# A change to a kernel

A Trainium2 kernel in Tile for eight cores. Each change is traced through the code before it is run; then its result is given, and at the end why.

## The inputs

From the reference program:

~~~python
D_MODEL = 1024
BATCH = 1
SEQ = 1024
DEPTH = 1
HEAD_DIM = 64
MIX_WIDTH = D_MODEL
A_HEADS = (MIX_WIDTH // 2) // HEAD_DIM
A_KV_HEADS = 2
A_GROUP = A_HEADS // A_KV_HEADS
B_HEADS = (MIX_WIDTH // 2) // HEAD_DIM
WINDOW = 128
BLOCK = 128
D_FF = 4 * D_MODEL
EPS = 1e-6
A_Q_W = A_HEADS * HEAD_DIM
A_KV_W = A_KV_HEADS * HEAD_DIM
B_W = B_HEADS * HEAD_DIM
IN_SPLITS = tuple(np.cumsum([A_Q_W, A_KV_W, A_KV_W, B_W, B_W, B_W]).tolist())
IN_WIDTH = A_Q_W + 2 * A_KV_W + 3 * B_W + B_HEADS
kernel_name = "hybrid_swa_sinks_fox_sqrelu"
_drawn_inputs = setup_float32
def setup_float32(seed: int = 0) -> dict:
    key = jax.random.key(0)
    ks = jax.random.split(key, 14)
    f32 = jnp.float32
    x = jax.random.normal(ks[0], (BATCH, SEQ, D_MODEL), f32)
    attn_norm_g = 1.0 + 0.02 * jax.random.normal(ks[1], (D_MODEL,), f32)
    w_in = jax.random.normal(ks[2], (D_MODEL, IN_WIDTH), f32) * D_MODEL ** -0.5
    b_forget = 2.0 + 0.5 * jax.random.normal(ks[3], (B_HEADS,), f32)
    q_norm_a = 1.0 + 0.02 * jax.random.normal(ks[4], (HEAD_DIM,), f32)
    k_norm_a = 1.0 + 0.02 * jax.random.normal(ks[5], (HEAD_DIM,), f32)
    sink_logits = 0.5 * jax.random.normal(ks[6], (A_HEADS,), f32)
    q_norm_b = 1.0 + 0.02 * jax.random.normal(ks[7], (HEAD_DIM,), f32)
    k_norm_b = 1.0 + 0.02 * jax.random.normal(ks[8], (HEAD_DIM,), f32)
    w_out = jax.random.normal(ks[9], (MIX_WIDTH, D_MODEL), f32) * MIX_WIDTH ** -0.5
    mlp_norm_g = 1.0 + 0.02 * jax.random.normal(ks[10], (D_MODEL,), f32)
    w_up = jax.random.normal(ks[11], (D_MODEL, D_FF), f32) * D_MODEL ** -0.5
    w_down = jax.random.normal(ks[12], (D_FF, D_MODEL), f32) * D_FF ** -0.5
    return {"x": x, "attn_norm_g": attn_norm_g, "w_in": w_in, "b_forget": b_forget,
            "q_norm_a": q_norm_a, "k_norm_a": k_norm_a, "sink_logits": sink_logits,
            "q_norm_b": q_norm_b, "k_norm_b": k_norm_b, "w_out": w_out,
            "mlp_norm_g": mlp_norm_g, "w_up": w_up, "w_down": w_down}
def setup_float32(seed=0):
    import zlib
    import numpy as np
    out = dict(_drawn_inputs(seed))
    spreads = {}
    factors = {'attn_norm_g': 4.898,
     'q_norm_a': 8.0,
     'k_norm_a': 8.0,
     'q_norm_b': 8.0,
     'k_norm_b': 8.0,
     'mlp_norm_g': 8.97,
     'sink_logits': 8.0}
    for name, (base, spread) in spreads.items():
        noise = np.random.default_rng([zlib.crc32(name.encode()), seed]).standard_normal(out[name].shape)
        drawn = base * np.exp(spread * noise) if base else spread * noise
        out[name] = __import__('jax').numpy.asarray(drawn.astype(out[name].dtype))
    for name, factor in factors.items():
        out[name] = (out[name] * factor).astype(out[name].dtype)
    return out
def setup_inputs():
    return {k: jnp.asarray(v).astype(jnp.bfloat16) for k, v in setup_float32(0).items()}
~~~

## The kernel

This version passes the check below.

~~~python
import ml_dtypes
import numpy as np
import concourse.bass as bass
import concourse.tile as tile
from concourse import mybir
from concourse.kernels.custom_comms.operand import DstId, get_peer_info, remote_transfer
from concourse.libnrt import PhysicalAddress, logical_to_physical_core_id
F32 = mybir.dt.float32
BF = mybir.dt.bfloat16
FP = mybir.dt.float16
ALU = mybir.AluOpType
ACT = mybir.ActivationFunctionType
AX = mybir.AxisListType
P = 128
NB = 8
GROUPS = [list(range(8))]
TG = [(0, 3), (3, 8)]
NEG = -1.0e30
EPS = 1e-6
MANUAL = {mybir.EngineType.PE, mybir.EngineType.Activation, mybir.EngineType.DVE, mybir.EngineType.Pool}
def input_shard_spec():
    return {}
def core_on_chip(arm, r):
    lg = arm.logical - arm.logical % 8 + r
    return PhysicalAddress.from_phys(logical_to_physical_core_id(lg, arm.node_id_4), node_id=arm.node_id_4)
def split_mask(mask):
    bits = [1 << b for b in range(16) if mask >> b & 1]
    n = len(bits) // 8
    return [sum(bits[g * n : (g + 1) * n]) for g in range(8)]
def tables():
    q = np.arange(P)[:, None]
    k = np.arange(P)[None, :]
    ident = np.eye(P, dtype=np.float32)
    causal = np.where(k <= q, 0.0, NEG).astype(np.float32)
    tri = (q <= k).astype(np.float32)
    ones = np.ones((P, P), np.float32)
    cst = np.concatenate([ident, causal, causal.T, tri, ones], 1)
    ab = np.zeros((8, P, 4 * P), np.float32)
    for h in range(8):
        s = 2.0 ** -(h + 1)
        diag = np.where(k <= q, -s * (q - k), NEG)
        prev = np.where(k > q, -s * (q + P - k), NEG)
        ab[h] = np.concatenate([prev, diag, prev.T, diag.T], 1)
    return cst.astype(ml_dtypes.bfloat16), ab.astype(ml_dtypes.bfloat16)
def kernel(tc, ins, outs):
    nc = tc.nc
    pid_s = nc.sync.partition_id()
    pid_g = nc.gpsimd.partition_id()
    pid_a = nc.scalar.partition_id()
    cst_np, ab_np = tables()
    cst_d = nc.inline_tensor(cst_np, name="cst_tab")
    ab_d = nc.inline_tensor(ab_np, name="ab_tab")
    x = ins["x"][0]
    w_in = ins["w_in"].rearrange("(c p) e -> p c e", p=P)
    w_out = ins["w_out"]
    w_up = ins["w_up"].rearrange("(c p) e -> p c e", p=P)
    w_down = ins["w_down"].rearrange("(c p) e -> p c e", p=P)
    out = outs[0][0]
    nc.scalar.preload_act_table_set("natural_log_exp_and_others")
    from contextlib import ExitStack
    with ExitStack() as st:
        cp = st.enter_context(tc.sbuf_pool(name="const", bufs=1))
        wp = st.enter_context(tc.sbuf_pool(name="wts", bufs=1))
        sp = st.enter_context(tc.sbuf_pool(name="work", bufs=2))
        ps = st.enter_context(tc.psum_pool(name="ps", bufs=1))
        xlo = wp.tile([P, 4, 1024], BF, name="xlo", tag="xlo")
        xhi = wp.tile([P, 4, 1024], BF, name="xhi", tag="wd1_2")
        xT = [(xlo if i < 4 else xhi)[:, i % 4, :].rearrange("p (c t) -> p c t", c=8) for i in range(NB)]
        sqs = [wp.tile([P, 4, 1024], BF, name=f"sqs{k}", tag=f"wd1_{k}") for k in range(2)]
        x0 = cp.tile([P, 1024], BF, name="x0")
        cst = cp.tile([P, 5 * P], BF, name="cst")
        wraw = wp.tile([P, 8, 512], BF, name="wraw", tag="wd1_3")
        g1r = cp.tile([8, P], BF, name="g1r")
        nc.sync.dma_start(out=x0[:], in_=x[0:P, :])
        nc.scalar.dma_start(out=cst[:, 0:P], in_=cst_d[:, 0:P])
        nc.scalar.dma_start(out=g1r[:], in_=ins["attn_norm_g"].rearrange("(c p) -> c p", p=P))
        wslot = wraw[:, :, 0:384].rearrange("p c (g u e) -> p c g u e", g=3, u=2)
        def wload(eng, pid, c0, g, u):
            col = (768 + 512 * g + pid * 64) if u == 0 else (pid * 64 if g == 0 else 384 + 128 * g + (pid // 4) * 64)
            cs = slice(c0, c0 + 4)
            eng.dma_start(out=wslot[:, cs, g, u, :], in_=w_in[:, cs, bass.ds(col, 64)])
        for c0, g in ((0, 0), (0, 1), (4, 0), (4, 1), (4, 2)):
            wload(nc.sync, pid_s, c0, g, 0)
        for c0, g in ((0, 0), (0, 1), (4, 0), (4, 1)):
            wload(nc.scalar, pid_a, c0, g, 1)
        wload(nc.gpsimd, pid_g, 0, 2, 0)
        wload(nc.gpsimd, pid_g, 0, 2, 1)
        nc.gpsimd.dma_start(out=wraw[:, :, 384:385], in_=w_in[:, :, bass.ds(2304 + pid_g, 1)])
        wload(nc.gpsimd, pid_g, 4, 2, 1)
        nc.sync.dma_start_transpose(out=xT[1], in_=x[P : 2 * P, :])
        sb = cp.tile([P, 2], BF, name="sb")
        for o, n in enumerate(("sink_logits", "b_forget")):
            nc.sync.dma_start(
                out=sb[:, o : o + 1],
                in_=ins[n][bass.ds(pid_s, 1)].rearrange("(o f) -> o f", o=1).broadcast_to([P, 1]),
            )
        gq = cp.tile([P, 4, 64], BF, name="gq")
        for o, n in enumerate(("q_norm_b", "q_norm_a", "k_norm_b", "k_norm_a")):
            nc.gpsimd.dma_start(
                out=gq[:, o, :], in_=ins[n].rearrange("(o f) -> o f", o=1).broadcast_to([P, 64])
            )
        nc.sync.dma_start_transpose(out=xT[2], in_=x[2 * P : 3 * P, :])
        nc.sync.dma_start(out=cst[:, P:], in_=cst_d[:, P:])
        abm = cp.tile([P, 4 * P], BF, name="abm")
        nc.sync.dma_start(out=abm[:], in_=ab_d[bass.ds(pid_s, 1), :, :].rearrange("o p f -> (o p) f"))
        g2r = cp.tile([8, P], BF, name="g2r")
        wo = wp.tile([P, 8, 1024], BF, name="wo")
        def load_wo(j):
            for z in range(2):
                nc.sync.dma_start(
                    out=wo[64 * z : 64 * z + 64, 2 * j : 2 * j + 2, :],
                    in_=w_out[z * 512 + j * 128 : z * 512 + (j + 1) * 128, :].rearrange("(r p) e -> p r e", p=64),
                )
        for i in range(3, NB):
            nc.sync.dma_start_transpose(out=xT[i], in_=x[i * P : (i + 1) * P, :])
            if i >= 4:
                load_wo(i - 4)
        nc.sync.dma_start(out=g2r[:], in_=ins["mlp_norm_g"].rearrange("(c p) -> c p", p=P))
        xown = cp.tile([P, 1024], BF, name="xown")
        nc.sync.dma_start(
            out=xown[:],
            in_=x.rearrange("(i r a) d -> r i a d", i=8, r=8)[bass.ds(pid_s, 1)].rearrange("o i a d -> (o i) a d"),
        )
        wu = [wp.tile([P, 8, 512], BF, name=f"wu{j}", tag=f"wu{j}") for j in range(8)]
        for j in range(8):
            n = 2 if j < 3 else 1
            for c in range(0, 8, n):
                nc.sync.dma_start(
                    out=wu[j][:, c : c + n, :], in_=w_up[:, c : c + n, j * 512 : (j + 1) * 512]
                )
        wd = [[wp.tile([P, 8, 512], BF, name=f"wd{h}_{j}", tag=f"wd{h}_{j}") for j in range(4)] for h in range(2)]
        def load_wd(h):
            for j in range(4):
                for c in range(8):
                    nc.sync.dma_start(
                        out=wd[h][j][:, c : c + 1, :],
                        in_=w_down[:, j * 8 + c : j * 8 + c + 1, h * 512 : (h + 1) * 512],
                    )
        load_wd(0)
        man = tc.manual_schedule(engines=MANUAL)
        st.enter_context(man)
        epsb = cp.tile([P, 1], F32, name="epsb")
        nc.vector.memset(epsb[:], EPS)
        onesb = cp.tile([P, 1], BF, name="onesb")
        nc.vector.memset(onesb[:], 1.0)
        qkT = cp.tile([P, 4, 1024], FP, name="qkT")
        vab = cp.tile([P, NB, 2, 65], BF, name="vab")
        nc.vector.memset(vab[:, :, :, 64:65], 1.0)
        tsrc = [cp.tile([P, 4, P], FP, name=f"tsrc{i}") for i in range(3)]
        maug = [cp.tile([P, 2, P], FP, name=f"maug{i}") for i in range(2)]
        es = [cp.tile([P, 2], F32, name=f"es{i}") for i in range(2)]
        for i in range(3):
            nc.vector.memset(tsrc[i][:], 0.0)
            nc.vector.memset(tsrc[i][:, 2:4, 64:65], 64.0)
            nc.vector.memset(tsrc[i][:, 0:1, 65:67], 64.0)
        for i in range(2):
            nc.vector.memset(maug[i][:], 0.0)
            nc.vector.memset(es[i][:], 0.0)
        spsum = cp.tile([P, 1], F32, name="spsum")
        nc.vector.memset(spsum[:], 0.0)
        idb = cst[:, 0:P]
        idf = cp.tile([P, P], FP, name="idf")
        nc.vector.tensor_copy(idf[:], idb)
        g1f = cp.tile([P, 8], F32, name="g1f")
        g1p = ps.tile([P, 8], BF, name="g1p", tag="tq")
        nc.tensor.transpose(g1p[:], g1r[:], idb[0:8, 0:8])
        nc.vector.tensor_copy(g1f[:], g1p[:])
        win = cp.tile([P, 8, 385], FP, name="win", tag="win")
        def scale_win(cs):
            for c in cs:
                if c % 4 < 3:
                    nc.vector.tensor_scalar(
                        out=win[:, c, :], in0=wraw[:, c, 0:385], scalar1=g1f[:, c : c + 1], scalar2=None, op0=ALU.mult
                    )
                else:
                    nc.scalar.activation(
                        out=win[:, c, :], in_=wraw[:, c, 0:385], func=ACT.Copy, scale=g1f[:, c : c + 1]
                    )
        recv = [cp.tile([16 * (b - a), 8, P], BF, name=f"recv{g}") for g, (a, b) in enumerate(TG)]
        S = {}
        R = {}
        def T0():
            tp = ps.tile([P, 8, P], BF, name="tp", tag="tp")
            for c in range(8):
                nc.tensor.transpose(tp[:, c, :], x0[:, c * P : (c + 1) * P], idb)
            warm = ps.tile([P, 4, P], BF, name="warm", tag="tq")
            for k in range(40):
                nc.tensor.transpose(warm[:, k % 4, :], idb, idb)
            nc.vector.tensor_copy(xT[0], tp[:])
        def Tsq(i):
            R["sqx", i] = sqx = sqs[i // 4][:, i % 4, :].rearrange("p (c t) -> p c t", c=8)
            (nc.vector if i < 6 else nc.gpsimd).tensor_tensor(out=sqx, in0=xT[i], in1=xT[i], op=ALU.mult)
        def J(i, lo=0, hi=8):
            if lo == 0:
                S[i] = dict(pj=ps.tile([P, 512], F32, name="pj", tag="tp" if i % 2 else "pj"))
            pj = S[i]["pj"]
            for c in range(lo, hi):
                nc.tensor.matmul(pj[:, 0:385], xT[i][:, c, :], win[:, c, :], start=(c == 0), stop=(c == 7))
            if hi == 8:
                sqx = R["sqx", i]
                for c in range(8):
                    nc.tensor.matmul(pj[:, 385:386], sqx[:, c, :], onesb[:], start=(c == 0), stop=(c == 7))
        def N1(i):
            b = S[i]
            b["pjs"] = pj = sp.tile([P, 386], F32, name="pjs")
            nc.scalar.copy(pj[:], b["pj"][:, 0:386])
        def N1b(i):
            b = S[i]
            pj = b["pjs"]
            b["r"] = r = sp.tile([P, 1], F32, name="r")
            nc.scalar.activation(out=r[:], in_=pj[:, 385:386], func=ACT.Ln, scale=1.0 / 1024, bias=epsb[:])
            yield
            b["sq"] = sq = sp.tile([P, 256], F32, name="sq")
            nc.scalar.activation(out=sq[:], in_=pj[:, 0:256], func=ACT.Square)
            yield
            nc.scalar.activation(out=r[:], in_=r[:], func=ACT.Exp, scale=-0.5)
            b["pg"] = pg = sp.tile([P, 256], F32, name="pg")
            nc.gpsimd.tensor_tensor(out=pg[:], in0=pj[:, 0:256], in1=gain[:], op=ALU.mult)
            if i < 4 or i == 7:
                VB(i)
            yield
        def VB(i):
            nc.gpsimd.tensor_scalar(
                out=vab[:, i, :, 0:64], in0=S[i]["pjs"][:, 256:384].rearrange("p (g d) -> p g d", g=2),
                scalar1=S[i]["r"][:], scalar2=None, op0=ALU.mult,
            )
        def A1(i):
            b = S[i]
            b["z"] = z = sp.tile([P, 1], F32, name="z")
            nc.scalar.activation(
                out=z[:], in_=b["pjs"][:, 384:385], func=ACT.Identity, scale=b["r"][:], bias=R["sbf"][:, 1:2]
            )
            yield
            b["a"] = a = sp.tile([P, 1], F32, name="a")
            nc.scalar.activation(out=a[:], in_=z[:], func=ACT.Abs)
            yield
            nc.scalar.activation(out=a[:], in_=a[:], func=ACT.Exp, scale=-1.0)
            yield
            nc.scalar.activation(out=a[:], in_=a[:], func=ACT.Ln, bias=1.0)
        def N2(i):
            b = S[i]
            pj = b["pjs"]
            b["v"] = v = sp.tile([P, 1], F32, name="v")
            nc.vector.tensor_scalar(
                out=v[:], in0=pj[:, 385:386], scalar1=64 * EPS / 1024, scalar2=64 * EPS * EPS,
                op0=ALU.mult, op1=ALU.add,
            )
            yield
            b["rs"] = rs = sp.tile([P, 4], F32, name="rs")
            nc.vector.tensor_reduce(
                out=rs[:], in_=b["sq"][:].rearrange("p (g d) -> p g d", g=4), axis=AX.X, op=ALU.add
            )
        def N3(i):
            b = S[i]
            rs = b["rs"]
            nc.scalar.activation(out=rs[:], in_=rs[:], func=ACT.Ln, bias=b["v"][:])
            nc.scalar.activation(out=rs[:], in_=rs[:], func=ACT.Exp, scale=-0.5)
        def TS(i):
            b = S[i]
            rs = b["rs"]
            nc.vector.tensor_tensor(
                out=tsrc[i % 3][:, :, 0:64],
                in0=b["pg"][:].rearrange("p (g d) -> p g d", g=4),
                in1=rs[:].unsqueeze(2).broadcast_to([P, 4, 64]),
                op=ALU.mult,
            )
        def N5(i):
            b = S[i]
            spl = sp.tile([P, 1], F32, name="spl")
            nc.vector.scalar_tensor_tensor(
                out=spl[:], in0=b["z"][:], scalar=0.0, in1=b["a"][:], op0=ALU.min, op1=ALU.subtract
            )
            yield
            hl = R["hl", i]
            nc.vector.tensor_copy(hl[:, 0:1], spl[:])
            yield
            nc.vector.tensor_tensor(out=hl[:, 1:2], in0=spl[:], in1=hl[:, 0:1], op=ALU.subtract)
            R["spl"] = spl
        def H(i):
            if i < NB - 1:
                spl = R["spl"]
                nc.gpsimd.tensor_tensor(out=spsum[:], in0=spsum[:], in1=spl[:], op=ALU.add)
                R["hl", i + 1] = h2 = sp.tile([P, 4], FP, name="hl", bufs=3)
                nc.gpsimd.tensor_copy(h2[:, 2:3], spsum[:])
                nc.gpsimd.tensor_tensor(out=h2[:, 3:4], in0=spsum[:], in1=h2[:, 2:3], op=ALU.subtract)
        def C(i, own=True):
            hl = R["hl", i]
            R["c1"] = c1 = S[i]["pj"][:, 400:401] if own else R["acc"][:, 130 + i % 2 : 131 + i % 2]
            nc.tensor.matmul(c1, tri, hl[:, 0:1], start=True, stop=False)
            nc.tensor.matmul(c1, tri, hl[:, 1:2], start=False, stop=(i == 0))
            if i > 0:
                nc.tensor.matmul(c1, ones, hl[:, 2:3], start=False, stop=False)
                nc.tensor.matmul(c1, ones, hl[:, 3:4], start=False, stop=True)
        def CE(i):
            c1 = R["c1"]
            ts = tsrc[i % 3]
            nc.vector.tensor_scalar(
                out=ts[:, 2, 65:66], in0=c1, scalar1=-1.0 / 64, scalar2=None, op0=ALU.mult
            )
            yield
            nc.vector.scalar_tensor_tensor(
                out=ts[:, 2, 66:67], in0=c1, scalar=-1.0 / 64, in1=ts[:, 2, 65:66], op0=ALU.mult, op1=ALU.subtract
            )
        def Q(i):
            ts = tsrc[i % 3]
            S[i]["tq"] = tq = ps.tile([P, 4, P], FP, name="tq", tag="tq")
            for s in range(4):
                nc.tensor.transpose(tq[:, s, :], ts[:, s, :], idf[:])
        def QE(i):
            nc.vector.tensor_copy(qkT[0:67, :, i * P : (i + 1) * P], S[i]["tq"][0:67, :, :])
        def chunks(i):
            lo = 0 if i > 0 else 1
            blks = [("A", s) for s in range(lo, 2)] + [("B", j) for j in range(i + 1)]
            return [blks[a : a + 4] for a in range(0, len(blks), 4)], lo
        def S1(i):
            t0 = slice(i * P, (i + 1) * P)
            chs, lo = chunks(i)
            S[i]["s1"] = []
            for ci, ch in enumerate(chs):
                s = ps.tile([P, 512], F32, name="s", tag="s", bufs=4)
                nA = sum(1 for t, _ in ch if t == "A")
                bl = [j for t, j in ch if t == "B"]
                if nA:
                    a0 = (i - 1 + lo) * P
                    nc.tensor.matmul(s[:, 0 : nA * P], idb, abm[:, lo * P : 2 * P], start=True, stop=False)
                    nc.tensor.matmul(
                        s[:, 0 : nA * P], qkT[0:67, 1, t0], qkT[0:67, 3, a0 : (i + 1) * P], start=False, stop=True
                    )
                if bl:
                    b0, b1 = bl[0], bl[-1]
                    has_d = b1 == i
                    nc.tensor.matmul(
                        s[:, nA * P : (nA + len(bl)) * P], qkT[0:67, 0, t0], qkT[0:67, 2, b0 * P : (b1 + 1) * P],
                        start=True, stop=not has_d,
                    )
                    if has_d:
                        e = nA + len(bl)
                        nc.tensor.matmul(
                            s[:, (e - 1) * P : e * P], idb, cmask[:, 0:P], start=False, stop=True
                        )
                S[i]["s1"].append((s, nA, len(bl)))
        def MAX(i):
            S[i]["mx"] = mx = sp.tile([P, 4], F32, name="mx")
            nb = 0
            for s, nA, nB in S[i]["s1"]:
                if nA == nB:
                    nc.vector.reduce_max(
                        mx[:, 0:2], s[:, 0 : (nA + nB) * P].rearrange("p (g f) -> p g f", g=2), axis=AX.X
                    )
                    nb += 1
                else:
                    if nA:
                        nc.vector.reduce_max(mx[:, 0:1], s[:, 0 : nA * P], axis=AX.X)
                    if nB:
                        nb += 1
                        nc.vector.reduce_max(mx[:, nb : nb + 1], s[:, nA * P : (nA + nB) * P], axis=AX.X)
                S[i]["nb"] = nb
                yield
        def MX(i):
            mx, nb = S[i]["mx"], S[i]["nb"]
            mg = maug[i % 2]
            if nb > 1:
                nc.vector.reduce_max(mx[:, 1:2], mx[:, 1 : nb + 1], axis=AX.X)
            yield
            nc.vector.tensor_scalar(
                out=mg[:, 1, 64:65], in0=mx[:, 0:1], scalar1=R["sbf"][:, 0:1], scalar2=-1.0 / 64, op0=ALU.max, op1=ALU.mult
            )
            yield
            nc.vector.tensor_scalar(
                out=mg[:, 0, 64:65], in0=mx[:, 1:2], scalar1=-1.0 / 64, scalar2=None, op0=ALU.mult
            )
        def ES(i):
            nc.scalar.activation(
                out=es[i % 2][:, 0:1], in_=maug[i % 2][:, 1, 64:65], func=ACT.Exp, scale=64.0, bias=R["sbf"][:, 0:1]
            )
        def M(i, tag="s", bufs=4):
            tm = ps.tile([P, 2, P], FP, name="tm", tag=tag, bufs=bufs)
            for s in range(2):
                nc.tensor.transpose(tm[:, s, :], maug[i % 2][:, s, :], idf[:])
            nc.scalar.copy(qkT[64:65, 0:2, i * P : (i + 1) * P], tm[64:65, :, :])
        def S2(i):
            t0 = slice(i * P, (i + 1) * P)
            chs, lo = chunks(i)
            S[i]["p"] = {}
            S[i]["s2"] = []
            for ci, ch in enumerate(chs):
                if i == 5 and ci == 1:
                    s = ps.tile([P, 4, P], F32, name="s2", tag="acc")
                else:
                    s = ps.tile([P, 4, P], F32, name="s2", tag="s", bufs=4)
                for b, (t, j) in enumerate(ch):
                    if t == "A":
                        kb = i - 1 + j
                        nc.tensor.matmul(
                            s[:, b, :], idb, abm[:, (2 + j) * P : (3 + j) * P], start=True, stop=False
                        )
                        nc.tensor.matmul(
                            s[:, b, :], qkT[0:67, 3, kb * P : (kb + 1) * P], qkT[0:67, 1, t0], start=False, stop=True
                        )
                    else:
                        nc.tensor.matmul(
                            s[:, b, :], qkT[0:67, 2, j * P : (j + 1) * P], qkT[0:67, 0, t0], start=True, stop=(j < i)
                        )
                        if j == i:
                            nc.tensor.matmul(s[:, b, :], idb, cmask[:, P : 2 * P], start=False, stop=True)
                S[i]["s2"].append((s, ch))
        def EXs(i):
            for ci in range(len(S[i]["s2"])):
                EX(i, ci)
                yield
        def EX(i, ci):
            s, ch = S[i]["s2"][ci]
            p = sp.tile([P, 4, P], BF, name="p", bufs=5)
            nc.scalar.activation(out=p[:, 0 : len(ch), :], in_=s[:, 0 : len(ch), :], func=ACT.Exp)
            for b, tj in enumerate(ch):
                S[i]["p"][tj] = p[:, b, :]
        def PV(i):
            lo = 0 if i > 0 else 1
            pt = S[i]["p"]
            S[i]["acc"] = acc = R["acc"][:, 0:130].rearrange("p (g d) -> p g d", g=2)
            for s in range(lo, 2):
                nc.tensor.matmul(acc[:, 0, :], pt["A", s], vab[:, i - 1 + s, 1, :], start=(s == lo), stop=(s == 1))
            for j in range(i + 1):
                nc.tensor.matmul(acc[:, 1, :], pt["B", j], vab[:, j, 0, :], start=(j == 0), stop=(j == i))
        def PN(i):
            acc = S[i]["acc"]
            den = sp.tile([P, 2], F32, name="den")
            nc.vector.tensor_tensor(out=den[:], in0=acc[:, :, 64], in1=es[i % 2][:], op=ALU.add)
            yield
            nc.vector.reciprocal(den[:], den[:])
            yield
            mix = sp.tile([P, 2, 64], BF, name="mix", bufs=8)
            nc.vector.tensor_tensor(
                out=mix[:], in0=acc[:, :, 0:64], in1=den[:].unsqueeze(2).broadcast_to([P, 2, 64]), op=ALU.mult
            )
            S[i] = dict(mix=mix)
        def OPT(g):
            n = 16 * (TG[g][1] - TG[g][0])
            rT = ps.tile([P, 8, n], BF, name="rT", tag="tq")
            for r in range(8):
                nc.tensor.transpose(rT[:, r, :], recv[g][:, r, :], idb[0:n, 0:n])
            mT = sp.tile([P, 8, n], BF, name=f"mT{g}", tag="mT")
            yield
            if g == 0:
                nc.scalar.copy(mT[:], rT[:])
            else:
                nc.vector.tensor_copy(mT[:], rT[:])
            R["mT", g] = mT
            yield
        def OP(g, z, parts, tag, bufs=1, evac=True, mid=False):
            mT = R["mT", g]
            hs = slice(TG[g][0] * 16, TG[g][1] * 16)
            nt = hs.stop - hs.start
            n = 8 // parts
            po = ps.tile([P, n, nt], F32, name="po", tag=tag, bufs=bufs)
            cs = slice(z * n, z * n + n)
            for c in range(n):
                w = slice((z * n + c) * P, (z * n + c + 1) * P)
                nc.tensor.matmul(po[:, c, :], xown[:, w], idb[:, hs], start=True, stop=False)
                for r in range(8):
                    nc.tensor.matmul(po[:, c, :], wo[:, r, w], mT[:, r, :], start=False, stop=(r == 7))
                if mid and 2 * c + 2 == n:
                    yield
            if not evac:
                yield
            nc.vector.tensor_tensor(
                out=R["hT"][:, cs, hs], in0=po[:], in1=R["g2f"][:, cs].unsqueeze(2).broadcast_to([P, n, nt]),
                op=ALU.mult,
            )
            yield
            nc.scalar.copy(R["x1T"][:, cs, hs], po[:])
            nc.scalar.activation(out=R["sqT"][:, cs, hs], in_=po[:], func=ACT.Square)
        def U(g, j, tag, pool=False, bufs=1):
            hs = slice(TG[g][0] * 16, TG[g][1] * 16)
            nt = hs.stop - hs.start
            pu = ps.tile([P, 4, nt], F32, name="pu", tag=tag, bufs=bufs)
            for f in range(4):
                for c in range(8):
                    nc.tensor.matmul(
                        pu[:, f, :], wu[j][:, c, f * P : (f + 1) * P], R["hT"][:, c, hs],
                        start=(c == 0), stop=(c == 7),
                    )
                if f < 3:
                    yield
            rl = sp.tile([P, 4, nt], F32, name="rl", tag="rl", bufs=2)
            nc.scalar.activation(out=rl[:], in_=pu[:], func=ACT.Relu)
            hd = R["hid"][:, j, :, hs]
            if pool:
                nc.gpsimd.tensor_tensor(out=hd, in0=rl[:], in1=rl[:], op=ALU.mult)
            else:
                nc.vector.scalar_tensor_tensor(
                    out=hd, in0=pu[:], scalar=0.0, in1=rl[:], op0=ALU.max, op1=ALU.mult
                )
            yield
        def X1a(h):
            if h == 0:
                R["xt"] = ps.tile([P, 8, P], BF, name="xt", tag="tq")
                R["ssp"] = ps.tile([P, 512], F32, name="ssp", tag="acc")
            for c in range(4 * h, 4 * h + 4):
                nc.tensor.transpose(R["xt"][:, c, :], R["x1T"][:, c, :], idb)
            for c in range(4 * h, 4 * h + 4):
                nc.tensor.matmul(R["ssp"][:, 0:1], R["sqT"][:, c, :], onesb[:], start=(c == 0), stop=(c == 7))
        def X1():
            R["tail"] = tail = wp.tile([P, 8, 1024], BF, name="tail", tag="wo")
            nc.vector.tensor_copy(tail[:, 0, :], R["xt"][:].rearrange("p c d -> p (c d)"))
            r2 = sp.tile([P, 1], F32, name="r2")
            nc.vector.tensor_scalar(
                out=r2[:], in0=R["ssp"][:, 0:1], scalar1=1.0 / 1024, scalar2=EPS, op0=ALU.mult, op1=ALU.add
            )
            nc.vector.reciprocal(r2[:], r2[:])
            R["r2"] = r2
        def send(i):
            mix = S[i]["mix"]
            g = next(k for k, (a, b) in enumerate(TG) if a <= i < b)
            a, b = TG[g]
            cc = R["cc"]
            incs[g] += cc.remote_dma_broadcast_einops(
                recv[g][16 * (i - a) : 16 * (i - a) + 16, :, :],
                mix[:].rearrange("p g d -> p (g d)"),
                remote_sem=cc.sems[g],
                rearrange="R (S a) f -> S a R f",
            )
        def arrive(g):
            cc = R["cc"]
            cc.wait_inc(cc.sems[g], incs[g], acquire=[recv[g][:]])
        def weave(*gens):
            gens = [g for g in gens if g is not None]
            while gens:
                gens = [g for g in gens if next(g, gens) is None]
        utags = ["tp", "acc", "tp", "tq", "tp", "s", "acc", "pj"]
        def U0(j):
            tag = utags[j] if j < 8 else ("tp", "pj")[j % 2]
            return U(j // 8, j % 8, tag, pool=j < 3, bufs=4 if tag == "s" else 1)
        if True:
            with ExitStack() as est:
                incs = [0, 0]
                T0()
                Tsq(0)
                scale_win(range(8))
                cmask = cst[:, P : 3 * P]
                tro = cp.tile([P, 2 * P], FP, name="tro")
                tri = tro[:, 0:P]
                ones = tro[:, P : 2 * P]
                R["sbf"] = sbf = cp.tile([P, 2], F32, name="sbf")
                g2f = cp.tile([P, 8], F32, name="g2f")
                gain = cp.tile([P, 256], F32, name="gain")
                nc.gpsimd.memset(gain[:, 128:256], 1.0)
                nc.gpsimd.tensor_tensor(
                    out=gain[:, 0:128].rearrange("p (g d) -> p g d", g=2),
                    in0=gq[:, 0:2, :], in1=gq[:, 2:4, :], op=ALU.mult,
                )
                nc.gpsimd.tensor_scalar(
                    out=gain[:, 0:128], in0=gain[:, 0:128], scalar1=8.0, scalar2=None, op0=ALU.mult
                )
                def banks(tag="acc"):
                    R["acc"] = ps.tile([P, 512], F32, name="acc", tag=tag)
                def quarters():
                    for j in range(16):
                        yield from U0(j)
                fq = quarters()
                def fill(n):
                    for _ in range(n):
                        next(fq)
                R["hl", 0] = sp.tile([P, 4], FP, name="hl", bufs=3)
                ok = lambda i: 0 <= i < NB
                banks()
                J(0)
                Tsq(1)
                nc.vector.tensor_copy(sbf[:], sb[:])
                nc.vector.tensor_copy(tro[:], cst[:, 3 * P : 5 * P])
                N1(0)
                weave(N1b(0))
                J(1)
                a0 = A1(0)
                next(a0)
                N1(1)
                weave(a0, N1b(1))
                weave(N2(0))
                Tsq(2)
                J(2)
                N3(0)
                weave(N5(0))
                H(0)
                TS(0)
                C(0, False)
                weave(CE(0))
                weave(A1(1))
                weave(N2(1))
                J(3, 0, 4)
                Tsq(3)
                Q(0)
                QE(0)
                N1(2)
                N3(1)
                weave(N5(1))
                H(1)
                TS(1)
                C(1, False)
                weave(CE(1))
                weave(N1b(2))
                S1(0)
                weave(MAX(0))
                Tsq(4)
                weave(A1(2))
                weave(MX(0), N2(2))
                Tsq(5)
                for s in range(3, NB):
                    if s == 4:
                        cc = R["cc"] = est.enter_context(
                            tc.collective(replica_groups=GROUPS, shared_outs=[r[:] for r in recv], sems=2)
                        )
                    if ok(s - 2):
                        Q(s - 2)
                        QE(s - 2)
                    if 3 <= s < 5:
                        Tsq(s + 3)
                    N3(s - 1)
                    pn = 4 < s < 8
                    weave(N5(s - 1), PN(s - 5) if pn else None)
                    if pn:
                        send(s - 5)
                    H(s - 1)
                    if s > 4:
                        VB(s - 1)
                    if ok(s - 3):
                        ES(s - 3)
                    if ok(s - 1):
                        TS(s - 1)
                    banks()
                    J(s, 4 if s == 3 else 0)
                    if ok(s - 3):
                        M(s - 3)
                    if ok(s - 1):
                        C(s - 1, s > 3)
                        weave(CE(s - 1))
                    N1(s)
                    weave(N1b(s))
                    if ok(s - 2):
                        S1(s - 2)
                        mx = MAX(s - 2)
                        if s == 7:
                            Q(6)
                            next(mx)
                            QE(6)
                        weave(mx)
                    if ok(s - 3):
                        S2(s - 3)
                    weave(A1(s), EXs(s - 3) if ok(s - 3) else None)
                    weave(MX(s - 2) if ok(s - 2) else None, N2(s))
                    if s == 4:
                        g2p = ps.tile([P, 8], BF, name="g2p", tag="s", bufs=4)
                        nc.tensor.transpose(g2p[:], g2r[:], idb[0:8, 0:8])
                        nc.vector.tensor_copy(g2f[:], g2p[:])
                    if ok(s - 4):
                        PV(s - 4)
                load_wd(1)
                mid = cp.tile([P, 3, 1024], BF, name="mid", tag="win")
                R["hT"] = mid[:, 0, :].rearrange("p (c t) -> p c t", c=8)
                R["x1T"] = mid[:, 1, :].rearrange("p (c t) -> p c t", c=8)
                R["sqT"] = mid[:, 2, :].rearrange("p (c t) -> p c t", c=8)
                R["hid"] = wp.tile([P, 8, 4, P], BF, name="hid", tag="xlo")
                R["g2f"] = g2f
                S1(6)
                arrive(0)
                op0 = OPT(0)
                next(op0)
                N3(7)
                M(5, "tp", 1)
                banks("pj")
                PV(4)
                weave(N5(7), PN(3))
                send(3)
                ES(5)
                next(op0)
                TS(7)
                C(7, False)
                weave(CE(7))
                m6 = MAX(6)
                next(m6)
                S2(5)
                weave(EXs(5))
                Q(7)
                QE(7)
                next(m6)
                oa = OP(0, 0, 2, "tp", evac=False)
                next(oa)
                weave(m6)
                S1(7)
                weave(MX(6))
                next(oa)
                ob = OP(0, 1, 2, "s", 4, evac=False, mid=True)
                next(ob)
                M(6, "tq", 1)
                next(ob)
                m7 = MAX(7)
                next(m7)
                banks("acc")
                PV(5)
                next(m7)
                S2(6)
                next(m7)
                next(ob)
                weave(PN(4), MX(7))
                send(4)
                weave(oa, EXs(6))
                ES(6)
                fill(4)
                weave(PN(5))
                send(5)
                M(7, "tq", 1)
                ES(7)
                banks("pj")
                PV(6)
                fill(2)
                S2(7)
                weave(EXs(7))
                weave(PN(6))
                send(6)
                fill(6)
                banks("pj")
                PV(7)
                weave(PN(7))
                send(7)
                arrive(1)
                weave(ob)
                fill(14)
                weave(OPT(1))
                fill(4)
                weave(OP(1, 0, 2, "s", 4))
                weave(OP(1, 1, 2, "s", 4))
                fill(2)
                X1a(0)
                for j in range(8):
                    fill(4)
                    if j == 1:
                        X1a(1)
                        X1()
            tail = R["tail"]
            every = [wp.tile([P, 2, 8, 256], BF, name=f"every{h}", tag=f"wu{h}") for h in range(2)]
            for e in every:
                nc.gpsimd.memset(e[:], 0.0)
            with tc.collective(replica_groups=GROUPS, shared_outs=[e[:] for e in every], sems=4) as c2:
                for q in range(4):
                    yq = tail[:, 1, q * 256 : (q + 1) * 256]
                    parts = [(0, 256)] if q < 3 else [(0, 128), (128, 256)]
                    for a, b in parts:
                        pd = ps.tile([P, 512], F32, name="pd", tag="s", bufs=4)
                        for fb in range(32):
                            nc.tensor.matmul(
                                pd[:, a:b],
                                R["hid"][:, fb // 4, fb % 4, :],
                                wd[q // 2][fb // 8][:, fb % 8, (q % 2) * 256 + a : (q % 2) * 256 + b],
                                start=(fb == 0), stop=(fb == 31),
                            )
                        nc.vector.scalar_tensor_tensor(
                            out=yq[:, a:b], in0=pd[:, a:b], scalar=R["r2"][:],
                            in1=tail[:, 0, q * 256 + a : q * 256 + b], op0=ALU.mult, op1=ALU.add,
                        )
                    ev = every[q // 2][:, q % 2]
                    for arm in tc.SwitchCoreId([mybir.EngineType.Pool]):
                        rank = arm.logical % 8
                        base = core_on_chip(arm, 0)
                        peer = get_peer_info(arm.pa, base)
                        masks = split_mask(peer.peer_dma_mask)
                        c2.remote_dma_fused([
                            remote_transfer(
                                dst_ids=[DstId(rid=peer.peer_routing_id, pnc=peer.peer_pid)],
                                dma_engine_mask=masks[i],
                                remote_sem=c2.sems[q].sem,
                                src=yq[16 * i : 16 * i + 16, :],
                                dst=ev[16 * rank : 16 * rank + 16, i, :],
                            )
                            for i in range(8)
                        ])
                        if rank == 0:
                            n = 0
                            for r in range(8):
                                n += bin(get_peer_info(core_on_chip(arm, r), base).peer_dma_mask).count("1")
                            c2.wait_inc(c2.sems[q], n, acquire=[ev])
        ov = out.rearrange("(i p) d -> p i d", i=8)
        for q in range(4):
            nc.sync.dma_start(out=ov[:, :, q * 256 : (q + 1) * 256], in_=every[q // 2][:, q % 2])
~~~

## The check

Each version is built for the chip and then run in the instruction-level simulator with its race detector on. The run must end, and the outputs must be finite and agree with the reference within bounds. A version can fail by a data race, a semaphore race, a deadlock, NaN or inf, wrong values, a read of memory that it has not written, or a refusal by the build. The simulator fills memory that was never written with NaN and refuses most reads of bytes that still belong to an earlier tile. Tile gives a tile its slot at its first write; tiles of one tag take their slots in the order in which the code first writes them, while other ready work may be reordered; a deadlock over slots is found when the kernel is built. The race detector takes semaphore waits and drains, with what follows from them, as order. Queue order serves between TensorE's matmuls and transposes, except in the row-tile case below; on another engine it does not order a compute instruction's write after an earlier compute instruction's read, whatever the distance. It also counts as data races, when nothing orders them, two engines on one PSUM bank and 32-partition quadrant, reads included; two matmuls from different row tiles of one tiling mode into one bank and quadrant; and two Pool instructions in which different Q7 cores both read or both write the same 16 partitions, the cores being counted from each operand's start partition. A wait on an engine's compute instruction covers its earlier compute instructions. Most reads of SBUF or PSUM bytes last written under another tensor's name are refused, padding included.

## Change 1, to the kernel above

~~~diff
--- before.py
+++ after.py
@@ -189,7 +189,7 @@
             nc.vector.tensor_copy(xT[0], tp[:])
         def Tsq(i):
             R["sqx", i] = sqx = sqs[i // 4][:, i % 4, :].rearrange("p (c t) -> p c t", c=8)
-            (nc.vector if i < 6 else nc.gpsimd).tensor_tensor(out=sqx, in0=xT[i], in1=xT[i], op=ALU.mult)
+            (nc.vector if i < 5 else nc.gpsimd).tensor_tensor(out=sqx, in0=xT[i], in1=xT[i], op=ALU.mult)
         def J(i, lo=0, hi=8):
             if lo == 0:
                 S[i] = dict(pj=ps.tile([P, 512], F32, name="pj", tag="tp" if i % 2 else "pj"))
@@ -563,6 +563,7 @@
                         next(fq)
                 R["hl", 0] = sp.tile([P, 4], FP, name="hl", bufs=3)
                 ok = lambda i: 0 <= i < NB
+                ahead = {3: 4, 4: 6, 5: 4, 6: 2, 7: 0, 8: 0}
                 banks()
                 J(0)
                 Tsq(1)
@@ -577,6 +578,7 @@
                 weave(a0, N1b(1))
                 weave(N2(0))
                 Tsq(2)
+                Tsq(3)
                 J(2)
                 N3(0)
                 weave(N5(0))
@@ -586,8 +588,8 @@
                 weave(CE(0))
                 weave(A1(1))
                 weave(N2(1))
-                J(3, 0, 4)
-                Tsq(3)
+                J(3, 0, ahead[3])
+                Tsq(4)
                 Q(0)
                 QE(0)
                 N1(2)
@@ -600,7 +602,6 @@
                 weave(N1b(2))
                 S1(0)
                 weave(MAX(0))
-                Tsq(4)
                 weave(A1(2))
                 weave(MX(0), N2(2))
                 Tsq(5)
@@ -612,8 +613,8 @@
                     if ok(s - 2):
                         Q(s - 2)
                         QE(s - 2)
-                    if 3 <= s < 5:
-                        Tsq(s + 3)
+                    if 3 < s < 6:
+                        Tsq(s + 2)
                     N3(s - 1)
                     pn = 4 < s < 8
                     weave(N5(s - 1), PN(s - 5) if pn else None)
@@ -627,9 +628,11 @@
                     if ok(s - 1):
                         TS(s - 1)
                     banks()
-                    J(s, 4 if s == 3 else 0)
+                    J(s, ahead[s])
                     if ok(s - 3):
                         M(s - 3)
+                    if ahead[s + 1]:
+                        J(s + 1, 0, ahead[s + 1])
                     if ok(s - 1):
                         C(s - 1, s > 3)
                         weave(CE(s - 1))
~~~

### Trace

1. Hunks in the diff's order.
- `Tsq`: index 5 moves from `nc.vector` to `nc.gpsimd`; touches `sqs[1]` (tag `wd1_1`) and `xT[5]`.
- New dict `ahead = {3: 4, 4: 6, 5: 4, 6: 2, 7: 0, 8: 0}`, plain Python.
- `Tsq(3)` is issued before `J(2)`.
- `J(3, 0, 4)` becomes `J(3, 0, ahead[3])`; `Tsq(4)` stands where `Tsq(3)` stood.
- The old `Tsq(4)` after `MAX(0)` goes.
- In the loop, `Tsq(s + 3)` for s = 3, 4 becomes `Tsq(s + 2)` for s = 4, 5.
- `J(s, 4 if s == 3 else 0)` becomes `J(s, ahead[s])`, and a new `J(s + 1, 0, ahead[s + 1])` stands between `M(s - 3)` and `C(s - 1, s > 3)`; PSUM tags `tp` and `pj`, one buffer each.

2. Is `tensor_tensor` legal on Pool for index 5? The operands are `sqx` and `xT[5]`, both bf16 in SBUF, and the op is a multiply. The Trainium skill's GPSIMD page forbids PSUM, and none is touched. Both operands start at partition 0 and span 128, so core k serves partitions 16k to 16k+15 for input and output alike. No core reads what a different core wrote here. Legal.

3. Is every square written before it is read? `J` reads `R["sqx", i]` only under `if hi == 8`. `Tsq(3)` comes before `J(2)`; the part with `hi == 8` for 3 is `J(3, 4)` at s = 3. `Tsq(4)` and `Tsq(5)` stand before the loop; `J(4, 6)` ends at s = 4 and `J(5, 4)` at s = 5. `Tsq(6)` is issued at s = 4 and read by `J(6, 2)` at s = 6; `Tsq(7)` at s = 5, read by `J(7, 0)` at s = 7. All eight are written exactly once, under the same tile names.
The squares read `xT[i]`, whose DMAs are issued near the top of the kernel, so the input also has a writer under that name. `xT[4]` to `xT[7]` are slices of `xhi`, and `load_wd(1)`, which reuses tags `wd1_1` and `wd1_2`, still comes after the loop.

4. Do the contraction ranges add up to eight chunks? J(3): 0–4 before the loop, 4–8 at s = 3. J(4): 0–6 at s = 3, 6–8 at s = 4. J(5): 0–4 at s = 4, 4–8 at s = 5. J(6): 0–2 at s = 5, 2–8 at s = 6. J(7): `ahead[7]` is 0, so the new call at s = 6 is skipped and `J(7, 0)` at s = 7 makes the tile and runs 0–8. At s = 7, `ahead[8]` is 0, also skipped. Each chunk occurs once, `start` only at c = 0, `stop` only at c = 7. A call with `lo > 0` finds `S[i]["pj"]` from the earlier call. `PN` replaces `S[s - 5]`, never `S[s + 1]`. The sums are complete.

5. Which PSUM slots do the early projections take? `tag="tp" if i % 2 else "pj"` with the pool's `bufs=1`: indices 3, 5, 7 share the one `tp` slot and 2, 4, 6 the one `pj` slot. An early `J(s + 1)` therefore needs the slot of `pj` number s − 1. Question: is every access to `pj` number s − 1 written before `J(s + 1, 0, ...)`?
- s = 3: `J(4, 0, 6)` wants `pj`, last held by number 2. `N1(2)` copied it out before the loop. The following `C(2, s > 3)` is `C(2, False)`, so `c1` is a column of `R["acc"]`, not of `pj` number 2. The slot can be released; this trip runs.
- s = 4: `J(4, 6)` finishes in `pj`, then `M(1)` (tag `s`), then `J(5, 0, 4)`. That wants `tp`, held by number 3. `N1(3)` read it at s = 3. But next comes `C(3, 4 > 3)`, that is `own=True`.

6. Following that trip. With `own` true, `C` sets `R["c1"] = c1 = S[i]["pj"][:, 400:401] if own else ...`, so `c1` is column 400 of `pj` number 3, in the `tp` slot. The four matmuls onto `tri` and `ones` write it, and `CE(3)` reads it on VectorE in two instructions. All are accessors of tile number 3, and a tile's release depends on all its accessors.
So the first matmul of `J(5, 0, 4)` can have its slot only after `C(3)` and `CE(3)`. `C(3)` is a TensorE instruction written after `J(5, 0, 4)`, and `man = tc.manual_schedule(engines=MANUAL)` lists `mybir.EngineType.PE`, so TensorE's instructions keep the written order. `J(5)` waits for number 3's release; number 3's release waits for `C(3)`; `C(3)` stands behind `J(5)` on TensorE. That is a cycle.

7. Could something open the cycle? A second `tp` buffer would, but `J` passes no `bufs`, and `ps` has `bufs=1`. `own` false would, but `s > 3` is true at s = 4. Placing `C` first would, but the new call precedes it in the loop body. Could free reordering run `C(3)` first? Its operands `hl` come from `N5(3)` and `H(2)`, both earlier, so it is ready; only the manual order on PE holds it back. The body of `manual_schedule` is not printed; its engine list is read as fixing the written order there. The printed code is written for that reading: `C(0, False)` follows `J(2)`, `C(1, False)` follows `J(3, 0, 4)`, and `C(7, False)` follows `M(5, "tp", 1)`, each diverted to `acc` after the owning slot has been asked for again.

8. Is it only one trip? At s = 5, `J(6, 0, 2)` wants `pj`, held by number 4, and `C(4, True)` afterwards writes number 4's column 400. The same cycle stands there. At s = 6 and 7 the new call is skipped, so `C(5, True)` and `C(6, True)` meet no early reuse.

9. Remaining places. A race on the bank between `J(5)` and `CE(3)` does not arise, since the slot is never granted to both. The moved squares on VectorE add work without new shared buffers: each writes its own slice of `sqs`. No SBUF tile is added, so space is unchanged. No semaphore or collective count is touched; `incs` and `send` keep their order.

10. Weighing. The squares, the chunk ranges and the engine move hold. The fault is the early projection at s = 4: it asks for the single `tp` slot while tile 3 still has `C(3)` to come behind it on TensorE and `CE(3)` after that on VectorE. Under the manual order this is certain on every schedule, and a slot cycle is found when the kernel is built, ahead of any value comparison. The forecast is a deadlock over slots.

Verdict before the run: it deadlocks (chance of passing: 4 in 100).

### Result

The version deadlocked.

~~~text
concourse.bass_interp.DeadlockException: Deadlock detected!
Tile pj_668 (needed by I-669, InstMatmult from kernel.py::198) is waiting for a slot of tag 'tp' of pool 'ps' (bufs=1); all of that tag's slots are held by pj_488.
Tile wd1_1_233 (needed by I-1052, InstDMACopy from kernel.py::135) is waiting for a slot of tag 'wd1_1' (without tag= or offset=, a tile's tag is its name) of pool 'wts' (bufs=1); all of that tag's slots are held by sqs1_116.
Tile wd1_2_234 (needed by I-1060, InstDMACopy from kernel.py::135) is waiting for a slot of tag 'wd1_2' (without tag= or offset=, a tile's tag is its name) of pool 'wts' (bufs=1); all of that tag's slots are held by xhi_114.
If the tiles on a line above must be live at the same time, raise bufs= for their tag or give some of them another tag.
Core 0, ins I-670, InstMatmult from kernel.py::198 deadlocked waiting for instruction I-669, InstMatmult from kernel.py::198 to start in instruction I-670
Core 0, ins I-671, InstMatmult from kernel.py::198 deadlocked waiting for instruction I-670, InstMatmult from kernel.py::198 to start in instruction I-671
Core 0, ins I-673, InstMatmult from kernel.py::289 deadlocked waiting for instruction I-672, InstMatmult from kernel.py::198 to start in instruction I-673
Core 0, ins I-674, InstMatmult from kernel.py::290 deadlocked waiting for instruction I-673, InstMatmult from kernel.py::289 to start in instruction I-674
Core 0, ins I-675, InstMatmult from kernel.py::292 deadlocked waiting for instruction I-674, InstMatmult from kernel.py::290 to start in instruction I-675
Core 0, ins I-676, InstMatmult from kernel.py::293 deadlocked waiting for instruction I-675, InstMatmult from kernel.py::292 to start in instruction I-676
Core 0, ins I-677, InstTensorScalarPtr from kernel.py::297 deadlocked waiting for instruction I-676, InstMatmult from kernel.py::293 to complete in instruction I-677
[cut]
~~~

## Trying a fix

Step 6 found it, step 8 its twin at s = 5. `pj_668` is projection 5, `pj_488` projection 3; I-673 to I-676 are `C(3)`, I-677 starts `CE(3)`. The `wd1_1` and `wd1_2` lines likely only follow. Trips with an early projection need their cumulative sums in `acc`.

~~~diff
--- before.py
+++ after.py
@@ -635,5 +635,5 @@
                         J(s + 1, 0, ahead[s + 1])
                     if ok(s - 1):
-                        C(s - 1, s > 3)
+                        C(s - 1, not ahead[s + 1])
                         weave(CE(s - 1))
                     N1(s)
~~~

At s = 4 and 5, column 130 or 131 of `acc` takes the sums, so tiles 3 and 4 need only the earlier `N1` to be released. The `acc` slot needs `PN(s - 5)`, already written before `banks()`. `PV(s - 4)` now shares that bank with `CE(s - 1)`, but comes later and must wait for it; columns are disjoint and the sum is complete. At s = 6 and 7 nothing changes. The main risk is a hidden fault elsewhere, and it seems small. Chance of passing: 91 in 100.

The patched version passed the check.

The run confirms that `C(3)` and `C(4)` in `acc` end the cycle; s = 4 and s = 5 were not tested apart, and the patched version was not run on a chip. The patch cures the fault and keeps every early projection. It gives up some freedom: both sums now wait for the `acc` slot. Calling `C` and `CE` before the early `J` would, by the same reading, also open the cycle, so "need their cumulative sums in `acc`" is too strong. "The `acc` slot needs `PN(s - 5)`" fails at s = 4, where no `PN` runs and `CE(2)` is the last user; at s = 5 `CE(3)` counts beside `PN(0)`.

## Why change 1 failed

The rule comes from code and message: a tile's slot frees only after its last accessor, and `manual_schedule` holds TensorE to the written order. Before the change, `J(s)` for s = 5 to 7 asked for the slot of projection s − 2 one trip after `C(s - 2, True)` had been written. Where a projection asked sooner, as `J(3, 0, 4)` before `C(1, False)`, the sum already went to `acc`.

On a chip. The build stops while the instructions are being ordered, so no program exists and nothing reaches a chip.

The trace in hindsight. The forecast was right, by the right cause. Steps 5 and 6 decided it.

Step 3 is false in a side remark: "whose DMAs are issued near the top" does not hold for i = 0, since `xT[0]` is written by `nc.vector.tensor_copy(xT[0], tp[:])` in T0; only 1 to 7 come by DMA. Step 9 is also false in a side remark: the moved squares add no work on VectorE, since squares 3 and 4 were on `nc.vector` before and square 5 leaves it for `nc.gpsimd`, so VectorE has one square fewer and Pool one more.

Step 7 rested on the unprinted body of `manual_schedule`; the message bears its reading out, as each listed matmul waits for its predecessor to start. Step 8's second cycle at s = 5, J(6, 0, 2) against C(4, True), was never run alone; the patched version lacks it, because its C(4) writes to `acc` and leaves projection 4 alone.

To carry over. When work for the next trip is pulled forward on an engine held to written order, list every later access to the tile whose slot it will take, including small side columns such as the one `C` writes into the projection bank.
